# A change to a kernel

A Trainium2 kernel in Tile for eight cores. Each change is traced through the code before it is run; then its result is given, and at the end why.

## The inputs

From the reference program:

~~~python
D_MODEL = 1024
BATCH = 1
SEQ = 256
DEPTH = 2
HEAD_DIM = 64
A_HEADS = 8
B_HEADS = 4
C_HEADS = 4
A_WIDTH = A_HEADS * HEAD_DIM
B_WIDTH = B_HEADS * HEAD_DIM
C_WIDTH = C_HEADS * HEAD_DIM
MIX_WIDTH = A_WIDTH + B_WIDTH + C_WIDTH
MOBA_BLOCK = 256
MOBA_TOPK = 3
MOBA_QCHUNK = 128
RET_CHUNK = 256
MLSTM_CHUNK = 128
PAD_MULT = 256
CONV_K = 4
RMS_EPS = 1e-6
HEAD_NORM_EPS = 1e-5
ROPE_BASE = 10000.0
SPLIT_SIZES = [A_WIDTH] * 4 + [B_WIDTH] * 4 + [C_WIDTH] * 5 + [C_HEADS, C_HEADS]
N_IN = sum(SPLIT_SIZES)
kernel_name = "hymba_style_moba_retention_mlstm_trunk"
_drawn_inputs = setup_float32
def setup_float32(seed: int = 0) -> dict:
    key = jax.random.key(0)
    ks = jax.random.split(key, 12)
    f32 = jnp.float32
    x = jax.random.normal(ks[0], (BATCH, SEQ, D_MODEL), f32)
    norm_w = 1.0 + 0.02 * jax.random.normal(ks[1], (DEPTH, D_MODEL), f32)
    w_in = jax.random.normal(ks[2], (DEPTH, D_MODEL, N_IN), f32) * D_MODEL ** -0.5
    conv_w = jax.random.normal(ks[3], (DEPTH, CONV_K, 2 * C_WIDTH), f32) * CONV_K ** -0.5
    conv_b = 0.02 * jax.random.normal(ks[4], (DEPTH, 2 * C_WIDTH), f32)
    i_bias = 0.1 * jax.random.normal(ks[5], (DEPTH, C_HEADS), f32)
    f_bias = jnp.linspace(3.0, 6.0, C_HEADS, dtype=f32)[None, :] + 0.1 * jax.random.normal(ks[6], (DEPTH, C_HEADS), f32)
    gate_bias = jnp.concatenate([i_bias, f_bias], axis=-1)
    ret_norm_w = 1.0 + 0.02 * jax.random.normal(ks[7], (DEPTH, B_WIDTH), f32)
    mlstm_norm_w = 1.0 + 0.02 * jax.random.normal(ks[8], (DEPTH, C_WIDTH), f32)
    w_out = jax.random.normal(ks[9], (DEPTH, MIX_WIDTH, D_MODEL), f32) * MIX_WIDTH ** -0.5
    final_norm_w = 1.0 + 0.02 * jax.random.normal(ks[10], (D_MODEL,), f32)
    return {"x": x, "norm_w": norm_w, "w_in": w_in, "conv_w": conv_w, "conv_b": conv_b,
            "gate_bias": gate_bias, "ret_norm_w": ret_norm_w, "mlstm_norm_w": mlstm_norm_w,
            "w_out": w_out, "final_norm_w": final_norm_w}
def setup_float32(seed=0):
    import zlib
    import numpy as np
    out = dict(_drawn_inputs(seed))
    spreads = {}
    factors = {'conv_b': 5.166, 'ret_norm_w': 5.813, 'mlstm_norm_w': 7.318, 'final_norm_w': 2.912}
    for name, (base, spread) in spreads.items():
        noise = np.random.default_rng([zlib.crc32(name.encode()), seed]).standard_normal(out[name].shape)
        drawn = base * np.exp(spread * noise) if base else spread * noise
        out[name] = __import__('jax').numpy.asarray(drawn.astype(out[name].dtype))
    for name, factor in factors.items():
        out[name] = (out[name] * factor).astype(out[name].dtype)
    return out
def setup_inputs():
    return {k: jnp.asarray(v).astype(jnp.bfloat16) for k, v in setup_float32(0).items()}
~~~

## The kernel

This version passes the check below.

~~~python
import math
import numpy as np
import concourse.bass as bass
from concourse import mybir
BF = mybir.dt.bfloat16
F32 = mybir.dt.float32
ALU = mybir.AluOpType
ACTF = mybir.ActivationFunctionType
AX = mybir.AxisListType
GROUPS = [list(range(8))]
NEG = -1.0e30
def input_shard_spec():
    eight = ("core_a", "core_b", "hbm")
    return {"w_out": (None, None, eight), "final_norm_w": (eight,)}
def _tables():
    cb = np.zeros((8, 128, 512), np.float32)
    fl = np.zeros((8, 128, 12), np.float32)
    theta = 1.0 / (10000.0 ** np.linspace(0.0, 1.0, 32))
    ang = np.arange(256)[None, :] * theta[:, None]
    cos, sin = np.cos(ang), np.sin(ang)
    cos64 = np.concatenate([cos, cos], 0)
    sin64 = np.concatenate([sin, -sin], 0)
    for r in range(8):
        slope = 2.0 ** (-(r + 1))
        fl[r, 64, 8:12] = (-slope, 0.0, 0.0, 1.0)
        fl[r, 65, 8:12] = (0.0, 1.0, slope, 0.0)
        if r < 4:
            cb[r, :, 0:256] = np.concatenate([cos64, cos64], 0)
            cb[r, :, 256:512] = np.concatenate([sin64, sin64], 0)
            fl[r, :, 1] = 1.0
            fl[r, :, 3] = 20.0
            fl[r, :, 7] = math.log(2.0 ** (5.0 + r) - 1.0)
        else:
            fl[r, :, 0] = 1.0
            fl[r, :, 2] = 0.5
            fl[r, :, 5] = 2.0
    return cb, fl
def kernel(tc, ins, outs):
    import ml_dtypes
    nc = tc.nc
    x, w_in, w_out = ins["x"], ins["w_in"], ins["w_out"]
    out = outs[0]
    V, S, G, T = nc.vector, nc.scalar, nc.gpsimd, nc.tensor
    cb_np, fl_np = _tables()
    cb_d = nc.inline_tensor(cb_np.astype(ml_dtypes.bfloat16), name="cb_tab")
    fl_d = nc.inline_tensor(fl_np, name="fl_tab")
    ENG = mybir.EngineType
    with (
        tc.sbuf_pool(name="const", bufs=1) as cp,
        tc.sbuf_pool(name="work", bufs=2) as wp,
        tc.psum_pool(name="psum", bufs=1) as pp,
        tc.manual_schedule(engines={ENG.PE, ENG.DVE, ENG.Activation, ENG.SP}),
    ):
        def bank(i, dt=F32):
            return pp.tile([128, 512 if dt == F32 else 1024], dt, name=f"bank{i}", tag=f"bank{i}")
        xs = [cp.tile([128, 1024], BF, name=f"xs{b}") for b in range(2)]
        nrow = cp.tile([16, 128], BF, name="nrow")
        crow = cp.tile([16, 128], BF, name="crow")
        fl = cp.tile([128, 12], F32, name="fl")
        gb8 = cp.tile([128, 2, 8], BF, name="gb8")
        fw = cp.tile([128, 128], BF, name="fw")
        cb = cp.tile([128, 512], BF, name="cb")
        xown = cp.tile([128, 2, 128], BF, name="xown")
        Wt = [cp.tile([128, 8, 584], BF, name=f"w{l}") for l in range(2)]
        Wo = [cp.tile([128, 8, 128], BF, name=f"wo{l}") for l in range(2)]
        wv = [w_in[l].rearrange("(k p) n -> p k n", p=128) for l in range(2)]
        wgr = [cp.tile([128, 8, 8], BF, name=f"wgr{l}") for l in range(2)]
        crowf = cp.tile([16, 512], BF, name="crowf")
        onesf = cp.tile([128, 128], F32, name="onesf")
        V.memset(onesf[:], 1.0)
        zrow = cp.tile([128, 256], F32, name="zrow")
        V.memset(zrow[:], 0.0)
        onesb = cp.tile([128, 256], BF, name="onesb")
        V.memset(onesb[:], 1.0)
        hrow = cp.tile([4, 256], BF, name="hrow")
        V.memset(crow[:], 0.0)
        identf = cp.tile([128, 128], F32, name="identf")
        G.affine_select(out=identf[:], in_=onesf[:], pattern=[[1, 128]], compare_op=ALU.is_equal, fill=0.0, base=0, channel_multiplier=-1)
        tri = cp.tile([128, 128], BF, name="tri")
        G.affine_select(out=tri[:], in_=onesb[:, 0:128], pattern=[[1, 128]], compare_op=ALU.is_ge, fill=0.0, base=0, channel_multiplier=-1)
        ntri = cp.tile([128, 128], BF, name="ntri")
        G.tensor_scalar(out=ntri[:], in0=tri[:], scalar1=-1.0, scalar2=1.0, op0=ALU.mult, op1=ALU.mult)
        nones = cp.tile([128, 128], BF, name="nones")
        V.memset(nones[:], -1.0)
        cmask = cp.tile([128, 128], BF, name="cmask")
        G.affine_select(out=cmask[:], in_=zrow[:, 0:128], pattern=[[-1, 128]], compare_op=ALU.is_ge, fill=NEG, base=0, channel_multiplier=1)
        iot = cp.tile([128, 256], F32, name="iot")
        G.iota(iot[64:66, :], pattern=[[1, 256]], base=0, channel_multiplier=0, allow_small_or_imprecise_dtypes=True)
        qkx = [cp.tile([66, 256], BF, name=f"qkx{h}") for h in range(2)]
        maskE = cp.tile([128, 128], F32, name="maskE")
        G.affine_select(out=maskE[:], in_=zrow[:, 0:128], pattern=[[1, 128]], compare_op=ALU.is_ge, fill=1.0e30, base=0, channel_multiplier=-1)
        def piece(l, c0, off, n=64):
            nc.sync.dma_start(out=Wt[l][:, :, c0:c0 + n], in_=wv[l][:, :, off if isinstance(off, slice) else bass.ds(off, n)])
        def load_wo(l):
            for h in range(2):
                nc.sync.dma_start(out=Wo[l][64 * h:64 * h + 64], in_=w_out[l, 512 * h:512 * h + 512, :].rearrange("(r p) n -> p r n", p=64))
        nc.sync.dma_start(out=xs[0][:], in_=x[0, 0:128, :])
        spid = nc.sync.partition_id()
        S.dma_start(out=nrow[:], in_=ins["norm_w"].rearrange("l (k p) -> (l k) p", p=128))
        S.dma_start(out=xs[1][:], in_=x[0, 128:256, :])
        S.preload_act_table_set("natural_log_exp_and_others")
        st = spid // 4
        ubase = nc.sync.snap(spid * 64 + st * 768 + 2048)
        piece(0, 128, ubase)
        nc.sync.dma_start(out=fl[:], in_=fl_d[bass.ds(spid, 1)].rearrange("o p n -> p (o n)"))
        nc.sync.dma_start(out=gb8[:], in_=ins["gate_bias"][:, :].unsqueeze(0).to_broadcast([128, 2, 8]))
        with nc.allow_non_contiguous_dma(reason="gate columns"):
            nc.sync.dma_start(out=wgr[0][:], in_=wv[0][:, :, 4352:4360])
        piece(0, 192, ubase + 256)
        G.dma_start(out=crowf[0:8, :], in_=ins["conv_w"].rearrange("l j c -> (l j) c"))
        G.dma_start(out=crowf[8:10, :], in_=ins["conv_b"][:, :])
        ugate = nc.sync.snap(spid * 64 + st * 1024 + 2816)
        abase = nc.sync.snap(spid * 64)
        vpid = nc.vector.partition_id()
        vc = nc.vector.snap(vpid % 4)
        vc64 = nc.vector.snap((vpid % 4) * 64)
        vn1 = nc.vector.snap(vpid + 8)
        G.dma_start(out=hrow[0:2, :], in_=ins["ret_norm_w"][:, :])
        G.dma_start(out=hrow[2:4, :], in_=ins["mlstm_norm_w"][:, :])
        nc.sync.dma_start(out=cb[:], in_=cb_d[bass.ds(spid, 1)].rearrange("o p n -> p (o n)"))
        piece(0, 0, abase)
        piece(0, 64, abase + 512)
        piece(0, 448, ubase + 512)
        piece(0, 512, ubase + 768)
        piece(0, 384, abase + 1024)
        piece(0, 320, ugate)
        piece(0, 256, abase + 1536)
        load_wo(0)
        nc.sync.dma_start(out=xown[:], in_=x[0].rearrange("(b p) d -> p b d", p=128)[:, :, bass.ds(spid * 128, 128)])
        def warm(n, cols=256):
            wps = bank(7)
            for _ in range(n):
                T.matmul(wps[:, 0:cols], lhsT=onesb[:, 0:128], rhs=onesb[:, 0:cols], start=True, stop=True)
        eps6 = cp.tile([128, 1], F32, name="eps6")
        V.memset(eps6[:], 1e-6)
        eps5 = cp.tile([128, 1], F32, name="eps5")
        V.memset(eps5[:], 1e-5)
        yU = cp.tile([128, 2, 128], F32, name="yU")
        V.memset(yU[:], 0.0)
        pexp = cp.tile([128, 2], F32, name="pexp")
        V.memset(pexp[:], -0.5)
        pbs = [cp.tile([128, 260], BF, name=f"pb{l}") for l in range(2)]
        for l in range(2):
            V.memset(pbs[l][:, 0:4], 0.0)
        vt = [cp.tile([128, 2, 130], BF, name=f"v{l}") for l in range(2)]
        identb = cp.tile([128, 128], BF, name="identb")
        V.tensor_copy(identb[:], identf[:])
        ident = identb[:]
        permb = cp.tile([128, 128], BF, name="permb")
        pv = permb[:].rearrange("p (g h c) -> p g h c", g=2, h=2)
        iv = identf[:].rearrange("p (g h c) -> p g h c", g=2, h=2)
        V.tensor_copy(pv[:, :, 0, :], iv[:, :, 1, :])
        V.tensor_copy(pv[:, :, 1, :], iv[:, :, 0, :])
        perm = permb[:]
        warm(8)
        ncp = bank(6, BF)
        T.transpose(ncp[:, 0:16], nrow[:, :], ident[0:16, 0:16])
        ncol = cp.tile([128, 16], F32, name="ncol")
        V.tensor_copy(ncol[:], ncp[:, 0:16])
        hT0 = cp.tile([128, 8, 256], BF, name="hT0")
        ss0 = cp.tile([128, 2], F32, name="ss0")
        tps = [[(bank(2, BF), 0), (bank(3, BF), 4)], [(bank(4, BF), 0), (bank(5, BF), 4), (bank(1, BF), 6)]]
        for b in range(2):
            junk = wp.tile([128, 1024], BF, name="junk")
            S.activation(junk[:], xs[b][:], ACTF.Square, accum_out=ss0[:, b:b + 1])
        def tp(b, k, n=1):
            p, k0 = [g for g in tps[b] if g[1] <= k][-1]
            return p[:, (k - k0) * 128:(k - k0 + n) * 128]
        def tposes(b):
            for k in range(8):
                T.transpose(tp(b, k), xs[b][:, k * 128:(k + 1) * 128], ident)
        def evac(b, k0, k1):
            V.tensor_tensor(out=hT0[:, k0:k1, b * 128:(b + 1) * 128], in0=tp(b, k0, k1 - k0).rearrange("p (k t) -> p k t", t=128),
                            in1=ncol[:, k0:k1].unsqueeze(2).to_broadcast([128, k1 - k0, 128]), op=ALU.mult)
        def evac_act(b, k):
            S.activation(hT0[:, k, b * 128:(b + 1) * 128], tp(b, k), ACTF.Copy, scale=ncol[:, k:k + 1])
        def wgate(l):
            V.tensor_scalar(out=Wt[l][:, :, 576:578], in0=wgr[l][:].rearrange("p k (a c) -> p k a c", a=2)[:, :, :, bass.ds(vc, 1)].rearrange("p k a c -> p k (a c)"), scalar1=fl[:, 0:1], scalar2=None, op0=ALU.mult)
        def rs_from(dst, src, eps, scale):
            S.activation(dst, src, ACTF.Ln, bias=eps[:], scale=scale)
            S.activation(dst, dst, ACTF.Exp, scale=-0.5)
        gb = cp.tile([128, 2, 2], F32, name="gb")
        dg = cp.tile([128, 2, 5, 128], BF, name="dg")
        ccol = cp.tile([128, 10], F32, name="ccol")
        cols = cp.tile([128, 16], F32, name="cols")
        nw1 = cp.tile([128, 1], F32, name="nw1")
        hwu = cp.tile([128, 2], F32, name="hwu")
        hcol = cp.tile([128, 4], F32, name="hcol")
        hsel = cp.tile([4, 128], BF, name="hsel")
        V.memset(hsel[:, 0:64], 0.0)
        tposes(0)
        evac(0, 0, 4)
        tposes(1)
        evac(0, 4, 8)
        warm(6)
        rc0 = cp.tile([128, 2], F32, name="rc0")
        evac_act(1, 6)
        S.activation(rc0[:], ss0[:], ACTF.Ln, bias=eps6[:], scale=1.0 / 1024.0)
        evac_act(1, 7)
        S.activation(rc0[:], rc0[:], ACTF.Exp, scale=-0.5)
        evac(1, 0, 4)
        wgate(0)
        evac(1, 4, 6)
        RB0 = cp.tile([128, 256], F32, name="RB0")
        tab = cp.tile([128, 2, 256], BF, name="tab")
        def diags(l, js):
            for j in js:
                c = ccol[:, 8 + l:9 + l] if j == 4 else ccol[:, 4 * l + j:4 * l + j + 1]
                G.tensor_scalar(out=dg[:, l, j, :], in0=ident, scalar1=c, scalar2=1.0, op0=ALU.mult, op1=ALU.mult)
        def dgv(l, js):
            for j in js:
                c = ccol[:, 8 + l:9 + l] if j == 4 else ccol[:, 4 * l + j:4 * l + j + 1]
                V.tensor_scalar(out=dg[:, l, j, :], in0=ident, scalar1=c, scalar2=None, op0=ALU.mult)
        def mktab(l):
            V.tensor_scalar(out=tab[:, l, :], in0=cb[:, 0:256], scalar1=ccol[:, 4 * l + 3:4 * l + 4], scalar2=None, op0=ALU.add)
        def consts_b():
            h2 = wp.tile([128, 2], F32, name="h2")
            G.tensor_scalar(out=hwu[:], in0=hcol[:, 0:2], scalar1=fl[:, 1:2], scalar2=0.5, op0=ALU.mult, op1=ALU.mult)
            G.tensor_scalar(out=h2[:], in0=hcol[:, 2:4], scalar1=fl[:, 0:1], scalar2=0.5, op0=ALU.mult, op1=ALU.mult)
            G.tensor_tensor(out=hwu[:], in0=hwu[:], in1=h2[:], op=ALU.add)
        def make_layer(l, hT, RB, rc):
            w = Wt[l]
            t = {}
            B2 = [128, 2, 64]
            def sb(name, shape, dt=F32):
                t[name] = wp.tile(shape, dt, name=name)
                return t[name]
            def proj(dst, c0, ks=range(8)):
                for k in ks:
                    T.matmul(dst, lhsT=w[:, k, c0:c0 + 128], rhs=hT[:, k, :], start=(k == 0), stop=(k == 7))
            def gates(b):
                t[f"gp{b}"] = bank(3 if b else 0)
                for k in range(8):
                    T.matmul(t[f"gp{b}"][:, 0:2], lhsT=hT[:, k, b * 128:(b + 1) * 128], rhs=w[:, k, 576:578], start=(k == 0), stop=(k == 7))
            def if2(b):
                if b == 0:
                    sb("if2", [128, 2, 2])
                V.scalar_tensor_tensor(out=t["if2"][:, b, :], in0=t[f"gp{b}"][:, 0:2], scalar=rc[:, b:b + 1], in1=gb[:, l, :], op0=ALU.mult, op1=ALU.add)
            def af():
                i = t["if2"]
                af = sb("af", [128, 2])
                V.scalar_tensor_tensor(out=af[:], in0=i[:, :, 1], scalar=-1.0, in1=i[:, :, 1], op0=ALU.mult, op1=ALU.max)
                S.activation(af[:], af[:], ACTF.Exp, scale=-1.0)
                S.activation(af[:], af[:], ACTF.Ln, bias=1.0)
            def set0():
                S.preload_act_table_set("exp_and_others")
            def set6():
                S.preload_act_table_set("natural_log_exp_and_others")
            def ihl():
                h = sb("ih", [128, 2, 2], BF)
                V.tensor_copy(h[:, 0, :], t["if2"][:, :, 0])
                V.tensor_tensor(out=h[:, 1, :], in0=t["if2"][:, :, 0], in1=h[:, 0, :], op=ALU.subtract)
            def lf():
                h, f = sb("lh", [128, 2, 2], BF), sb("lf", [128, 2])
                V.scalar_tensor_tensor(out=h[:, 0, :], in0=t["if2"][:, :, 1], scalar=0.0, in1=t["af"][:], op0=ALU.min, op1=ALU.subtract)
                V.scalar_tensor_tensor(out=f[:], in0=t["if2"][:, :, 1], scalar=0.0, in1=t["af"][:], op0=ALU.min, op1=ALU.subtract)
            def lf2():
                V.tensor_tensor(out=t["lh"][:, 1, :], in0=t["lf"][:], in1=t["lh"][:, 0, :], op=ALU.subtract)
            def abi():
                t["ab"] = p = bank(4)
                for b in range(2):
                    for j in range(2):
                        T.matmul(p[:, b * 128:(b + 1) * 128], lhsT=t["ih"][:, j, b:b + 1].to_broadcast([128, 128]), rhs=ident, start=(j == 0 and b == 0), stop=False)
            def abf():
                p, h = t["ab"], t["lh"]
                for j in range(2):
                    last = j == 1
                    T.matmul(p[:, 0:128], lhsT=h[:, j, 0:1].to_broadcast([128, 128]), rhs=ntri[:], start=False, stop=False)
                    T.matmul(p[:, 128:256], lhsT=h[:, j, 0:1].to_broadcast([128, 128]), rhs=nones[:], start=False, stop=False)
                    T.matmul(p[:, 128:256], lhsT=h[:, j, 1:2].to_broadcast([128, 128]), rhs=ntri[:], start=False, stop=last)
            def fp():
                t["fp"] = p = bank(0)
                h = t["lh"]
                for j in range(2):
                    T.matmul(p[:, 0:2], lhsT=tri[:], rhs=h[:, j, :], start=(j == 0), stop=False)
                for j in range(2):
                    T.matmul(p[:, 1:2], lhsT=onesb[:, 0:128], rhs=h[:, j, 0:1], start=False, stop=(j == 1))
            def ac():
                V.tensor_tensor(out=sb("ac", [128, 2])[:], in0=t["if2"][:, :, 0], in1=t["fp"][:, 0:2], op=ALU.subtract)
            def fc():
                V.tensor_scalar(out=sb("fc", [128, 2])[:], in0=t["fp"][:, 0:2], scalar1=-1.0, scalar2=math.log(2.0), op0=ALU.mult, op1=ALU.add)
            def scan():
                V.tensor_tensor_scan(out=sb("mx", [128, 384])[:, 0:256], data0=t["ab"][:, 0:256], data1=zrow[:], initial=0.0, op0=ALU.max, op1=ALU.max)
            def mrow():
                h = sb("mh", [1, 2, 256], BF)
                S.copy(h[:, 0, :], t["mx"][0:1, 0:256])
                G.tensor_tensor(out=h[:, 1, :], in0=t["mx"][0:1, 0:256], in1=h[:, 0, :], op=ALU.subtract)
            def mp():
                t["mp"] = p = bank(7)
                for b in range(2):
                    for j in range(2):
                        T.matmul(p[:, b:b + 1], lhsT=t["mh"][:, j, b * 128:(b + 1) * 128], rhs=onesb[0:1, 0:1], start=(b == 0 and j == 0), stop=(b == 1 and j == 1))
            def masks():
                mx = t["mx"]
                V.tensor_tensor(out=mx[:, 256:384], in0=mx[:, 128:256], in1=maskE[:], op=ALU.add)
                G.tensor_tensor(out=mx[:, 0:128], in0=mx[:, 0:128], in1=maskE[:], op=ALU.add)
            def exps():
                et = sb("et", [128, 384])
                S.activation(et[:, 256:384], t["mx"][:, 256:384], ACTF.Exp, bias=t["ac"][:, 1:2], scale=-1.0)
                S.activation(et[:, 0:256], t["mx"][:, 0:256], ACTF.Exp, bias=t["ac"][:, 0:1], scale=-1.0)
            def flo():
                f = sb("flo", [128, 2])
                for b in range(2):
                    S.activation(f[:, b:b + 1], t["mp"][:, b:b + 1], ACTF.Exp, scale=-1.0, bias=t["fc"][:, b:b + 1])
            def pu(ks):
                if 0 in ks:
                    t["pu"] = bank(1)
                proj(t["pu"][:, 0:256], 128, ks)
            def pb():
                V.tensor_tensor(out=pbs[l][:, 4:260], in0=t["pu"][:, 0:256], in1=RB[:], op=ALU.mult)
            def upre():
                t["up"] = p = bank(3)
                T.matmul(p[:, 0:256], lhsT=dg[:, l, 4, :], rhs=onesb[:, 0:256], start=True, stop=False)
            def conv3():
                p = t["up"]
                for j in range(3 if l else 4):
                    T.matmul(p[:, 0:256], lhsT=dg[:, l, j, :], rhs=pbs[l][:, 1 + j:257 + j], start=False, stop=False)
            def conv():
                p = t["up"]
                T.matmul(p[:, 0:256], lhsT=ident, rhs=t["pc"][:], start=False, stop=False)
                T.matmul(p[:, 0:256], lhsT=perm, rhs=t["psn"][:], start=False, stop=True)
            def eu():
                S.activation(sb("eu", [128, 256])[:], t["up"][:, 0:256], ACTF.Tanh, bias=fl[:, 3:4], scale=fl[:, 2:3])
            def quku():
                V.scalar_tensor_tensor(out=sb("qu", [64, 256], BF)[:], in0=t["eu"][0:64], scalar=1.0, in1=t["up"][0:64, 0:256], op0=ALU.add, op1=ALU.mult)
                V.scalar_tensor_tensor(out=sb("ku", [64, 256], BF)[:], in0=t["eu"][64:128], scalar=1.0, in1=t["up"][64:128, 0:256], op0=ALU.add, op1=ALU.mult)
            def su():
                t["su"] = p = bank(0)
                T.matmul(p[:, 0:256], lhsT=t["ku"][:, 0:128], rhs=t["qu"][:], start=True, stop=True)
                T.matmul(p[:, 256:384], lhsT=t["ku"][:, 128:256], rhs=t["qu"][:, 128:256], start=True, stop=True)
            def pa(ks):
                if 0 in ks:
                    t["pa"] = bank(5)
                proj(t["pa"][:, 0:256], 0, ks)
            def qa():
                t["qa"] = qkx[0]
                V.scalar_tensor_tensor(out=t["qa"][0:64, :], in0=t["pa"][0:64, 0:256], scalar=0.125, in1=RB[0:64, :], op0=ALU.mult, op1=ALU.mult)
            def ka():
                t["ka"] = qkx[1]
                V.tensor_tensor(out=t["ka"][0:64, :], in0=t["pa"][64:128, 0:256], in1=RB[64:128, :], op=ALU.mult)
            def sam():
                t["sa"] = p = bank(1)
                T.matmul(p[:, 0:128], lhsT=ident, rhs=cmask[:], start=True, stop=False)
                T.matmul(p[:, 256:384], lhsT=ident, rhs=cmask[:], start=False, stop=False)
            def sa():
                p, q, k = t["sa"], t["qa"], t["ka"]
                T.matmul(p[:, 0:128], lhsT=q[:, 0:128], rhs=k[:, 0:128], start=False, stop=False)
                for i in range(2):
                    T.matmul(p[:, 128 + 128 * i:256 + 128 * i], lhsT=q[:, 128:256], rhs=k[:, 128 * i:128 * i + 128], start=False, stop=(i == 1))
            def nm():
                n = sb("nm", [128, 2])
                V.tensor_reduce(out=n[:, 0:1], in_=t["sa"][:, 0:128], axis=AX.X, op=ALU.max, negate=True)
                V.tensor_reduce(out=n[:, 1:2], in_=t["sa"][:, 128:384], axis=AX.X, op=ALU.max, negate=True)
            def pm():
                p, s = sb("pm", [128, 384], BF), sb("sm", [128, 2])
                S.activation(p[:, 0:128], t["sa"][:, 0:128], ACTF.Exp, bias=t["nm"][:, 0:1], accum_out=s[:, 0:1])
                S.activation(p[:, 128:384], t["sa"][:, 128:384], ACTF.Exp, bias=t["nm"][:, 1:2], accum_out=s[:, 1:2])
            def ptp():
                t["ptp"] = p = bank(5, BF)
                for i in range(3):
                    T.transpose(p[:, i * 128:(i + 1) * 128], t["pm"][:, i * 128:(i + 1) * 128], ident)
            def pt():
                S.copy(sb("pt", [128, 384], BF)[:], t["ptp"][:, 0:384])
            def tok(b, ks=range(8)):
                if 0 in ks:
                    t[f"tk{b}"] = bank(6 if b else 2)
                for k in ks:
                    T.matmul(t[f"tk{b}"][:, 0:192], lhsT=hT[:, k, b * 128:(b + 1) * 128], rhs=w[:, k, 384:576], start=(k == 0), stop=(k == 7))
            def tok0a():
                tok(0, range(5))
            def tok0b():
                tok(0, range(5, 8))
            def pc():
                V.tensor_tensor(out=sb("pc", [128, 256], BF)[:], in0=pbs[l][:, 4:260], in1=tab[:, l, :] if l else cb[:, 0:256], op=ALU.mult)
            def psn():
                (G if l else V).tensor_tensor(out=sb("psn", [128, 256], BF)[:], in0=pbs[l][:, 4:260], in1=cb[:, 256:512], op=ALU.mult)
            def vv(b):
                S.activation(vt[l][:, b, 0:128], t[f"tk{b}"][:, 0:128], ACTF.Copy, scale=rc[:, b:b + 1])
            def vvv(b):
                V.tensor_scalar(out=vt[l][:, b, 0:128], in0=t[f"tk{b}"][:, 0:128], scalar1=rc[:, b:b + 1], scalar2=None, op0=ALU.mult)
            def arc():
                G.tensor_scalar(out=sb("arc", [128, 2])[:], in0=rc[:], scalar1=fl[:, 2:3], scalar2=1.0, op0=ALU.mult, op1=ALU.mult)
                G.tensor_scalar(out=sb("hrc", [128, 2])[:], in0=rc[:], scalar1=0.5, scalar2=1.0, op0=ALU.mult, op1=ALU.mult)
            def eo(b):
                if b == 0:
                    sb("eo", [128, 2, 64])
                S.activation(t["eo"][:, b, :], t[f"tk{b}"][:, 128:192], ACTF.Tanh, bias=fl[:, 3:4], scale=t["arc"][:, b:b + 1])
            def wm():
                V.scalar_tensor_tensor(out=sb("wm", [128, 384], BF)[:], in0=t["su"][:, 0:384], scalar=0.03125, in1=t["et"][:], op0=ALU.mult, op1=ALU.mult)
            def ou():
                t["ou"] = p = bank(4)
                m, v = t["wm"], vt[l]
                T.matmul(p[:, 0:65], lhsT=m[:, 0:128], rhs=v[:, 0, 64:129], start=True, stop=True)
                T.matmul(p[:, 66:131], lhsT=m[:, 128:256], rhs=v[:, 0, 64:129], start=True, stop=False)
                T.matmul(p[:, 66:131], lhsT=m[:, 256:384], rhs=v[:, 1, 64:129], start=False, stop=True)
            def hh1():
                ouv = t["ou"][:, 0:132].rearrange("p (b c) -> p b c", b=2)
                dd, d1 = sb("dd", [128, 2]), sb("d1", [128, 2])
                V.tensor_tensor(out=d1[:], in0=ouv[:, :, 64], in1=t["flo"][:], op=ALU.max)
                h = sb("hh", B2)
                V.scalar_tensor_tensor(out=h[:], in0=t["eo"][:], scalar=1.0, in1=ouv[:, :, 0:64], op0=ALU.add, op1=ALU.mult)
                V.scalar_tensor_tensor(out=dd[:], in0=ouv[:, :, 64], scalar=-1.0, in1=d1[:], op0=ALU.mult, op1=ALU.max)
                G.tensor_tensor(out=dd[:], in0=dd[:], in1=dd[:], op=ALU.mult)
            def hh2a():
                h = t["hh"]
                bs, mv, q4 = sb("bs", [128, 2, 6]), sb("mv", [128, 2, 2]), sb("q4", [128, 2])
                for b in range(2):
                    V.bn_stats(out=bs[:, b, :], in_=h[:, b, :])
                for b in range(2):
                    V.bn_aggr(out=mv[:, b, :], in_=bs[:, b, :])
            def hh2b():
                mv, q4 = t["mv"], t["q4"]
                V.scalar_tensor_tensor(out=q4[:], in0=t["dd"][:], scalar=1e-5, in1=mv[:, :, 1], op0=ALU.mult, op1=ALU.add)
                nmr = sb("nmr", [128, 2])
                V.scalar_tensor_tensor(out=nmr[:], in0=mv[:, :, 0], scalar=-1.0, in1=rc[:], op0=ALU.mult, op1=ALU.mult)
                rq = sb("rq", [128, 2])
                G.tensor_tensor(out=rq[:], in0=q4[:], in1=pexp[:], op=ALU.pow)
            def rqa():
                V.reciprocal(t["sm"][:], t["sm"][:])
                V.tensor_tensor(out=sb("rqa", [128, 2])[:], in0=rc[:], in1=t["sm"][:], op=ALU.mult)
            def oa():
                t["oa"] = p = bank(0)
                q, v = t["pt"], vt[l]
                T.matmul(p[:, 0:64], lhsT=q[:, 0:128], rhs=v[:, 0, 0:64], start=True, stop=True)
                T.matmul(p[:, 64:128], lhsT=q[:, 128:256], rhs=v[:, 0, 0:64], start=True, stop=False)
                T.matmul(p[:, 64:128], lhsT=q[:, 256:384], rhs=v[:, 1, 0:64], start=False, stop=True)
            def gg(b):
                t[f"gg{b}"] = p = bank(3 if b else 2)
                for k in range(8):
                    T.matmul(p[:, 0:128], lhsT=hT[:, k, b * 128:(b + 1) * 128], rhs=w[:, k, 256:384], start=(k == 0), stop=(k == 7))
            def eg(b):
                if b == 0:
                    sb("eg", [128, 2, 128])
                S.activation(t["eg"][:, b, :], t[f"gg{b}"][:, 0:128], ACTF.Tanh, scale=t["hrc"][:, b:b + 1])
            def sg(b):
                if b == 0:
                    sb("sg", [128, 2, 128])
                V.scalar_tensor_tensor(out=t["sg"][:, b, :], in0=t["eg"][:, b, :], scalar=1.0, in1=t[f"gg{b}"][:, 0:128], op0=ALU.add, op1=ALU.mult)
            def ya():
                y = sb("yA", B2, BF)
                for b in range(2):
                    V.scalar_tensor_tensor(out=y[:, b, :], in0=t["oa"][:, 64 * b:64 * b + 64], scalar=t["rqa"][:, b:b + 1], in1=t["sg"][:, b, 0:64], op0=ALU.mult, op1=ALU.mult)
            def hm():
                h = sb("hm", B2)
                for b in range(2):
                    S.activation(h[:, b, :], t["hh"][:, b, :], ACTF.Identity, bias=t["nmr"][:, b:b + 1], scale=rc[:, b:b + 1])
            def yu():
                for b in range(2):
                    V.scalar_tensor_tensor(out=yU[:, b, 64:128], in0=t["hm"][:, b, :], scalar=t["rq"][:, b:b + 1], in1=t["sg"][:, b, 64:128], op0=ALU.mult, op1=ALU.mult)
            def yma():
                yp = [bank(1, BF), bank(4, BF)]
                for b in range(2):
                    T.transpose(yp[b][0:64, 0:128], t["yA"][:, b, :], ident)
                    S.activation(yma_[l][b][:], yp[b][0:64, 0:128], ACTF.Copy, scale=0.5)
            def ymu():
                yp = [bank(5), bank(6)]
                for b in range(2):
                    T.transpose(yp[b][:, 0:128], yU[:, b, :], identf[:])
                S.activation(ymu_[l][0][64:128, :], yp[0][64:128, 0:128], ACTF.Copy, scale=hwu[64:128, l:l + 1])
                V.tensor_scalar(out=ymu_[l][1][64:128, :], in0=yp[1][64:128, 0:128], scalar1=hwu[64:128, l:l + 1], scalar2=None, op0=ALU.mult)
            env = dict(locals())
            env["warm"] = warm
            return lambda names: [env[n.split(":")[0]](*([eval(n.split(":")[1])] if ":" in n else [])) for n in names.split()] and t
        yma_ = [[cp.tile([64, 128], BF, name=f"yma{l}{b}") for b in range(2)] for l in range(2)]
        ymu_ = [[cp.tile([128, 128], BF, name=f"ymu{l}{b}") for b in range(2)] for l in range(2)]
        yas = [cp.tile([128, 8, 256], BF, name=f"yas{l}") for l in range(2)]
        def split_gather(l):
            def run():
                y = yas[l]
                dst = [y[0:64, :, 0:128], y[0:64, :, 128:256], y[64:128, :, 0:128], y[64:128, :, 128:256]]
                src = [yma_[l][0][:], yma_[l][1][:], ymu_[l][0][64:128, :], ymu_[l][1][64:128, :]]
                with tc.collective(replica_groups=GROUPS, shared_outs=dst, sems=4) as cc:
                    incs = [cc.remote_dma_broadcast_einops(dst[i], src[i], remote_sem=cc.sems[i], repeat="R p f -> S p R f") for i in range(4)]
                    for i in range(4):
                        cc.wait_inc(cc.sems[i], incs[i], acquire=[dst[i]])
                return y
            return run
        def gather(dst, src):
            with tc.collective(replica_groups=GROUPS, shared_outs=[dst], sems=1) as cc:
                (recv,) = cc.sems
                inc = cc.remote_dma_broadcast_einops(dst, src, remote_sem=recv, repeat="R p f -> S p R f")
                cc.wait_inc(recv, inc, acquire=[dst])
        def w2_piece(i, held=False):
            if i == 0:
                with nc.allow_non_contiguous_dma(reason="gate columns"):
                    nc.sync.dma_start(out=wgr[1][:], in_=wv[1][:, :, 4352:4360])
                return
            v1 = [(128, ubase), (192, ubase + 256), (448, ubase + 512), (512, ubase + 768), (384, abase + 1024), (0, abase), (64, abase + 512), (320, ugate), (256, abase + 1536)][i - 1]
            if held is not False:
                V.tensor_copy(Wt[1][64:128, 0, v1[0]:v1[0] + 2], held)
            piece(1, *v1)
        for i in range(6):
            w2_piece(i)
        def rc_split(rc, l):
            h = cp.tile([128, 2, 2], BF, name=f"rch{l}")
            def hi():
                V.tensor_copy(h[:, 0, :], rc[:])
            def lo():
                V.tensor_tensor(out=h[:, 1, :], in0=rc[:], in1=h[:, 0, :], op=ALU.subtract)
            return h, hi, lo
        def rb_mm(h):
            rb = bank(6)
            for b in range(2):
                for j in range(2):
                    T.matmul(rb[:, b * 128:(b + 1) * 128], lhsT=h[:, j, b:b + 1].to_broadcast([128, 128]), rhs=ident, start=(j == 0), stop=(j == 1))
            return rb
        rch0, rhi0, rlo0 = rc_split(rc0, 0)
        L = make_layer(0, hT0, RB0, rc0)
        def mkgb(l):
            V.scalar_tensor_tensor(out=gb[:, l, :], in0=gb8[:, l, :].rearrange("p (a c) -> p a c", a=2)[:, :, bass.ds(vc, 1)].rearrange("p a c -> p (a c)"), scalar=fl[:, 0:1], in1=fl[:, 6:8], op0=ALU.mult, op1=ALU.add)
        L("gates:0 gates:1")
        mkgb(0)
        rhi0()
        L("if2:0")
        rlo0()
        L("pu:range(8) if2:1 af")
        rb = rb_mm(rch0)
        V.tensor_copy(crow[0:10, 0:64], crowf[0:10, bass.ds(vc64, 64)])
        V.tensor_copy(crow[0:10, 64:128], crowf[0:10, 256:512][:, bass.ds(vc64, 64)])
        S.copy(RB0[:], rb[:, 0:256])
        L("ihl")
        ccp = bank(2, BF)
        T.transpose(ccp[:, 0:16], crow[:, :], ident[0:16, 0:16])
        L("abi warm:3 lf set0")
        V.tensor_scalar(out=ccol[:], in0=ccp[:, 0:10], scalar1=fl[:, 0:1], scalar2=None, op0=ALU.mult)
        diags(0, (4, 0))
        for h in range(2):
            G.tensor_scalar(out=qkx[h][64:66, :], in0=iot[64:66, :], scalar1=fl[64:66, 8 + 2 * h:9 + 2 * h], scalar2=fl[64:66, 9 + 2 * h:10 + 2 * h], op0=ALU.mult, op1=ALU.add)
        for l in range(2):
            for b in range(2):
                G.tensor_copy(vt[l][:, b, 128:129], fl[:, 5:6])
        L("lf2")
        V.tensor_copy(hsel[:, 64:128], hrow[:, bass.ds(vc64, 64)])
        L("pb arc abf fp")
        dgv(0, (1, 2, 3))
        L("pc psn scan upre conv3 conv")
        hcp = bank(2, BF)
        T.transpose(hcp[:, 16:20], hsel[:, :], ident[0:4, 0:4])
        L("pa:range(8) ac fc")
        V.tensor_copy(hcol[:], hcp[:, 16:20])
        L("masks")
        consts_b()
        L("eu exps mrow quku qa ka tok0a su tok0b sam sa mp tok:1 wm")
        L("nm vv:0 eo:0 flo vvv:1")
        mkgb(1)
        V.tensor_copy(nw1[:], ncol[:, bass.ds(vn1, 1)])
        L("pm eo:1 gg:0 ou ptp gg:1 hh1 hh2a rqa hh2b eg:0 pt eg:1 hm sg:0 oa sg:1 ya warm:5")
        ga = split_gather(0)
        L("yma yu ymu set6 warm:9")
        for i in (6, 7):
            w2_piece(i, ymu_[0][1][64:128, 0:2])
        mktab(1)
        wgate(1)
        dgv(1, (4, 0, 1, 2))
        ya0 = ga()
        x1p = [bank(0), bank(2)]
        for b in range(2):
            T.matmul(x1p[b][:, 0:128], lhsT=xown[:, b, :], rhs=ident, start=True, stop=False)
        for b in range(2):
            for r in range(8):
                T.matmul(x1p[b][:, 0:128], lhsT=Wo[0][:, r, :], rhs=ya0[:, r, b * 128:(b + 1) * 128], start=False, stop=(r == 7))
        x1n = [cp.tile([128, 128], BF, name=f"x1n{b}") for b in range(2)]
        x1m = cp.tile([128, 256], BF, name="x1m")
        sq = cp.tile([128, 256], BF, name="sq")
        for b in range(2):
            if b:
                V.tensor_scalar(out=x1n[b][:], in0=x1p[b][:, 0:128], scalar1=nw1[:], scalar2=None, op0=ALU.mult)
            else:
                S.activation(x1n[b][:], x1p[b][:, 0:128], ACTF.Copy, scale=nw1[:])
            S.activation(sq[:, b * 128:(b + 1) * 128], x1p[b][:, 0:128], ACTF.Square)
        warm(4)
        sp_ = bank(6)
        for b in range(2):
            T.matmul(sp_[:, b:b + 1], lhsT=sq[:, b * 128:(b + 1) * 128], rhs=onesb[:, 0:1], start=True, stop=True)
        warm(3)
        ssm = cp.tile([128, 2], F32, name="ssm")
        V.tensor_copy(ssm[:], sp_[:, 0:2])
        for b in range(2):
            V.tensor_copy(x1m[:, b * 128:(b + 1) * 128], x1p[b][:, 0:128])
        hT1 = cp.tile([128, 8, 256], BF, name="hT1")
        ssa = cp.tile([128, 8, 2], F32, name="ssa")
        with tc.collective(replica_groups=GROUPS, shared_outs=[hT1[:], ssa[:]], sems=3) as cc:
            incs = []
            for b in range(2):
                incs.append(cc.remote_dma_broadcast_einops(hT1[:, :, b * 128:(b + 1) * 128], x1n[b][:], remote_sem=cc.sems[b], repeat="R p f -> S p R f"))
            inc2 = cc.remote_dma_broadcast_einops(ssa[:], ssm[:], remote_sem=cc.sems[2], repeat="R p f -> S p R f")
            cc.wait_inc(cc.sems[0], incs[0], acquire=[hT1[:, :, 0:128]])
            cc.wait_inc(cc.sems[1], incs[1], acquire=[hT1[:, :, 128:256]])
            cc.wait_inc(cc.sems[2], inc2, acquire=[ssa[:]])
        ss1 = cp.tile([128, 2], F32, name="ss1")
        L = None
        V.tensor_reduce(out=ss1[:], in_=ssa[:].rearrange("p r b -> p b r"), axis=AX.X, op=ALU.add)
        rc1 = cp.tile([128, 2], F32, name="rc1")
        rs_from(rc1[:], ss1[:], eps6, 1.0 / 1024.0)
        RB1 = cp.tile([128, 256], F32, name="RB1")
        rch1, rhi1, rlo1 = rc_split(rc1, 1)
        L = make_layer(1, hT1, RB1, rc1)
        L("gates:0 tok:0 gates:1 pu:range(5)")
        L("if2:0")
        rhi1()
        L("if2:1")
        rlo1()
        L("af")
        rb = rb_mm(rch1)
        L("pu:range(5,8) ihl")
        for i in (8, 9):
            w2_piece(i, hT1[64:128, 0, 128:130])
        V.tensor_copy(Wo[1][0:64, 0, 0:2], hT1[0:64, 0, 128:130])
        load_wo(1)
        nc.sync.dma_start(out=fw[:], in_=ins["final_norm_w"][:].unsqueeze(0).to_broadcast([128, 128]))
        S.copy(RB1[:], rb[:, 0:256])
        L("set0 lf lf2 pb abi abf fp arc vv:0 eo:0 pa:range(8) psn scan pc ac fc masks mrow qa ka upre conv3 conv eu exps tok:1 sam sa mp quku flo su gg:0 vv:1 eo:1 nm wm warm:2 ou gg:1 pm eg:0 ptp eg:1 hh1 hh2a rqa hh2b warm:5 pt hm oa sg:0 sg:1 ya warm:4")
        ga = split_gather(1)
        L("yma yu ymu set6 warm:5")
        ya1 = ga()
        op = [bank(0), bank(2)]
        om = [cp.tile([128, 128], BF, name=f"om{b}") for b in range(2)]
        oss = [cp.tile([128, 1], F32, name=f"oss{b}") for b in range(2)]
        oma = [cp.tile([128, 8, 128], BF, name=f"oma{b}") for b in range(2)]
        osa = [cp.tile([128, 8, 1], F32, name=f"osa{b}") for b in range(2)]
        for b in range(2):
            T.matmul(op[b][:, 0:128], lhsT=x1m[:, b * 128:(b + 1) * 128], rhs=ident, start=True, stop=False)
        for b in range(2):
            for r in range(8):
                T.matmul(op[b][:, 0:128], lhsT=ya1[:, r, b * 128:(b + 1) * 128], rhs=Wo[1][:, r, :], start=False, stop=(r == 7))
        junk3 = wp.tile([128, 128], F32, name="junk3")
        for b in range(2):
            S.activation(junk3[:], op[b][:, 0:128], ACTF.Square, accum_out=oss[b][:])
            V.tensor_tensor(out=om[b][:], in0=op[b][:, 0:128], in1=fw[:], op=ALU.mult)
        with tc.collective(replica_groups=GROUPS, shared_outs=[oma[0][:], oma[1][:], osa[0][:], osa[1][:]], sems=4) as cc:
            dsts = (osa[0], oma[0], osa[1], oma[1])
            incs = [cc.remote_dma_broadcast_einops(d[:], m[:], remote_sem=cc.sems[i], repeat="R p f -> S p R f") for i, (d, m) in enumerate(zip(dsts, (oss[0], om[0], oss[1], om[1])))]
            for i, d in enumerate(dsts):
                cc.wait_inc(cc.sems[i], incs[i], acquire=[d[:]])
        st_ = cp.tile([128, 2], F32, name="st")
        fin = cp.tile([128, 2, 1024], BF, name="fin")
        def rstd(b):
            V.tensor_reduce(out=st_[:, b:b + 1], in_=osa[b][:].rearrange("p r o -> p o r"), axis=AX.X, op=ALU.add)
            rs_from(st_[:, b:b + 1], st_[:, b:b + 1], eps6, 1.0 / 1024.0)
        def emit(b, c0, c1, e):
            V.tensor_scalar(out=fin[:, b, 128 * c0:128 * c1], in0=oma[b][:, c0:c1].rearrange("p r d -> p (r d)"), scalar1=st_[:, b:b + 1], scalar2=None, op0=ALU.mult)
            e.dma_start(out=out[0, b * 128:(b + 1) * 128, 128 * c0:128 * c1], in_=fin[:, b, 128 * c0:128 * c1])
        rstd(0)
        rstd(1)
        emit(0, 0, 2, nc.sync)
        emit(0, 2, 8, S)
        emit(1, 0, 4, nc.sync)
        emit(1, 4, 8, S)
~~~

## The check

Each version is built for the chip and then run in the instruction-level simulator with its race detector on. The run must end, and the outputs must be finite and agree with the reference within bounds. A version can fail by a data race, a semaphore race, a deadlock, NaN or inf, wrong values, a read of memory that it has not written, or a refusal by the build. The simulator fills memory that was never written with NaN and refuses most reads of bytes that still belong to an earlier tile. Tile gives a tile its slot at its first write; tiles of one tag take their slots in the order in which the code first writes them, while other ready work may be reordered; a deadlock over slots is found when the kernel is built.

## Change 1, to the kernel above

~~~diff
--- before.py
+++ after.py
@@ -159,7 +159,7 @@
         V.tensor_copy(ncol[:], ncp[:, 0:16])
         hT0 = cp.tile([128, 8, 256], BF, name="hT0")
         ss0 = cp.tile([128, 2], F32, name="ss0")
-        tps = [[(bank(2, BF), 0), (bank(3, BF), 4)], [(bank(4, BF), 0), (bank(5, BF), 4), (bank(1, BF), 6)]]
+        tps = [[(bank(0, BF), 0), (bank(2, BF), 2), (bank(3, BF), 5)], [(bank(4, BF), 0), (bank(5, BF), 3), (bank(1, BF), 6)]]
         for b in range(2):
             junk = wp.tile([128, 1024], BF, name="junk")
             S.activation(junk[:], xs[b][:], ACTF.Square, accum_out=ss0[:, b:b + 1])
@@ -188,19 +188,23 @@
         hcol = cp.tile([128, 4], F32, name="hcol")
         hsel = cp.tile([4, 128], BF, name="hsel")
         V.memset(hsel[:, 0:64], 0.0)
+        def mkgb(l):
+            V.scalar_tensor_tensor(out=gb[:, l, :], in0=gb8[:, l, :].rearrange("p (a c) -> p a c", a=2)[:, :, bass.ds(vc, 1)].rearrange("p a c -> p (a c)"), scalar=fl[:, 0:1], in1=fl[:, 6:8], op0=ALU.mult, op1=ALU.add)
         tposes(0)
-        evac(0, 0, 4)
+        evac(0, 0, 2)
+        evac(0, 2, 5)
         tposes(1)
-        evac(0, 4, 8)
+        evac(0, 5, 8)
         warm(6)
         rc0 = cp.tile([128, 2], F32, name="rc0")
         evac_act(1, 6)
         S.activation(rc0[:], ss0[:], ACTF.Ln, bias=eps6[:], scale=1.0 / 1024.0)
         evac_act(1, 7)
         S.activation(rc0[:], rc0[:], ACTF.Exp, scale=-0.5)
-        evac(1, 0, 4)
+        evac(1, 0, 3)
         wgate(0)
-        evac(1, 4, 6)
+        mkgb(0)
+        evac(1, 3, 6)
         RB0 = cp.tile([128, 256], F32, name="RB0")
         tab = cp.tile([128, 2, 256], BF, name="tab")
         def diags(l, js):
@@ -367,9 +371,9 @@
                 for k in ks:
                     T.matmul(t[f"tk{b}"][:, 0:192], lhsT=hT[:, k, b * 128:(b + 1) * 128], rhs=w[:, k, 384:576], start=(k == 0), stop=(k == 7))
             def tok0a():
-                tok(0, range(5))
+                tok(0, range(3))
             def tok0b():
-                tok(0, range(5, 8))
+                tok(0, range(3, 8))
             def pc():
                 V.tensor_tensor(out=sb("pc", [128, 256], BF)[:], in0=pbs[l][:, 4:260], in1=tab[:, l, :] if l else cb[:, 0:256], op=ALU.mult)
             def psn():
@@ -506,41 +510,37 @@
             return rb
         rch0, rhi0, rlo0 = rc_split(rc0, 0)
         L = make_layer(0, hT0, RB0, rc0)
-        def mkgb(l):
-            V.scalar_tensor_tensor(out=gb[:, l, :], in0=gb8[:, l, :].rearrange("p (a c) -> p a c", a=2)[:, :, bass.ds(vc, 1)].rearrange("p a c -> p (a c)"), scalar=fl[:, 0:1], in1=fl[:, 6:8], op0=ALU.mult, op1=ALU.add)
-        L("gates:0 gates:1")
-        mkgb(0)
+        L("gates:0 gates:1 pu:range(3)")
         rhi0()
+        V.tensor_copy(crow[0:10, 0:64], crowf[0:10, bass.ds(vc64, 64)])
         L("if2:0")
         rlo0()
-        L("pu:range(8) if2:1 af")
-        rb = rb_mm(rch0)
-        V.tensor_copy(crow[0:10, 0:64], crowf[0:10, bass.ds(vc64, 64)])
         V.tensor_copy(crow[0:10, 64:128], crowf[0:10, 256:512][:, bass.ds(vc64, 64)])
-        S.copy(RB0[:], rb[:, 0:256])
-        L("ihl")
+        L("if2:1 af")
         ccp = bank(2, BF)
         T.transpose(ccp[:, 0:16], crow[:, :], ident[0:16, 0:16])
-        L("abi warm:3 lf set0")
+        rb = rb_mm(rch0)
+        S.copy(RB0[:], rb[:, 0:256])
+        L("pu:range(3,8) set0")
         V.tensor_scalar(out=ccol[:], in0=ccp[:, 0:10], scalar1=fl[:, 0:1], scalar2=None, op0=ALU.mult)
+        L("ihl abi upre")
+        dgv(0, (1, 2, 3))
+        L("lf")
         diags(0, (4, 0))
         for h in range(2):
             G.tensor_scalar(out=qkx[h][64:66, :], in0=iot[64:66, :], scalar1=fl[64:66, 8 + 2 * h:9 + 2 * h], scalar2=fl[64:66, 9 + 2 * h:10 + 2 * h], op0=ALU.mult, op1=ALU.add)
         for l in range(2):
             for b in range(2):
                 G.tensor_copy(vt[l][:, b, 128:129], fl[:, 5:6])
-        L("lf2")
         V.tensor_copy(hsel[:, 64:128], hrow[:, bass.ds(vc64, 64)])
-        L("pb arc abf fp")
-        dgv(0, (1, 2, 3))
-        L("pc psn scan upre conv3 conv")
+        L("lf2 pb arc abf fp pc psn scan conv3 conv")
         hcp = bank(2, BF)
         T.transpose(hcp[:, 16:20], hsel[:, :], ident[0:4, 0:4])
         L("pa:range(8) ac fc")
         V.tensor_copy(hcol[:], hcp[:, 16:20])
         L("masks")
         consts_b()
-        L("eu exps mrow quku qa ka tok0a su tok0b sam sa mp tok:1 wm")
+        L("eu exps mrow quku qa ka su tok0a sam sa tok0b mp tok:1 wm")
         L("nm vv:0 eo:0 flo vvv:1")
         mkgb(1)
         V.tensor_copy(nw1[:], ncol[:, bass.ds(vn1, 1)])
~~~

### Trace

1. The diff, hunk by hunk.
 - `tps`: block 0 now uses banks 0, 2, 3 with starts 0, 2, 5. Block 1 uses banks 4, 5, 1 with starts 0, 3, 6.
 - `mkgb` is defined earlier. The evacuations become `evac(0, 0, 2)`, `evac(0, 2, 5)`, `evac(0, 5, 8)`, `evac(1, 0, 3)`, `evac(1, 3, 6)`, and `mkgb(0)` is placed between the last two.
 - `tok0a` and `tok0b` split the k range at 3 instead of 5 (bank 2).
 - Layer 0 opening: `pu` is split at k=3 (bank 1), the `crow` copies move up, the `ccp` transpose (bank 2) goes before `rb_mm` (bank 6), and `set0` and the `ccol` write move. `upre` (bank 3, reads `dg`) moves up behind `abi`, `dgv(0, (1, 2, 3))` moves up, and `lf` follows it ahead of `diags(0, (4, 0))`.
 - `su` (bank 0) now precedes both halves of `tok` 0, and `tok0b` follows `sa`.

2. Transposes by hand. `tp(b, k)` takes the last group whose start is at most k.
 - Block 0: k=0,1 go to bank 0 columns 0..255; k=2,3,4 to bank 2 columns 0..383; k=5,6,7 to bank 3 columns 0..383.
 - `evac(0, 0, 2)`, `evac(0, 2, 5)` and `evac(0, 5, 8)` each stay in one group.
 - Block 1: k=0..2 in bank 4, k=3..5 in bank 5, k=6,7 in bank 1. `evac(1, 0, 3)` and `evac(1, 3, 6)` match, and `evac_act` takes 6 and 7.
 - All of k=0..7 of `hT0` is written for both blocks. The widest group is 384 bf16, or 768 bytes, inside a 2 KiB bank. The indices close.

3. Does bank 0 collide with another tile? Its next owner is `gates(0)`, `t[f"gp{b}"] = bank(3 if b else 0)`, first written after `evac(0, 0, 2)`, the last reader of the earlier tile. Bank 6 holds `ncp`, untouched by `tps`. Tag order is bank0: tps, gp0, fp, su; each earlier tile has its readers ahead of the next first write (`if2:0` before `fp`; `ac fc` before `su`). It closes.

4. `mkgb(0)` reads `gb8`, `fl` and the register `vc`. Both loads are issued near the start, `vc` is snapped before this point, and `gb` is declared before the moved definition. `if2` reads `gb[:, 0, :]` afterwards. This closes.

5. Split `pu`. `pu:range(3)` creates bank 1 and k=0 starts the group; `pu:range(3,8)` continues it and k=7 stops it. Between them run `T.transpose(ccp...)` in bank 2 and `rb_mm` in bank 6. The Trainium skill's PSUM page limits a start's clearing to the bank that holds its output, so the open sum in bank 1 survives. Bank 1's earlier tile was read by `evac_act(1, 6)` and `evac_act(1, 7)` before this.

6. `crow`: `V.memset(crow[:], 0.0)` fills all 16 rows; the two copies write rows 0..9 before `T.transpose(ccp[:, 0:16], crow[:, :], ...)`. `ccp` takes bank 2 after `evac(0, 2, 5)`. `ccol` is written from `ccp` before `dgv` and `diags` use it. `rch0` has `hi` and `lo` written before `rb_mm(rch0)`. All close.

7. `abi` needs `t["ih"]`, written by `ihl` just ahead. It opens bank 4, last read by `evac(1, 0, 3)`. `abf` continues it after `lf` and `lf2` have written `lh`. `lf` needs `if2` and `af`, and both exist. `set0` comes after the Exp and Ln of `af`; `lf` itself runs on the Vector engine. This closes.

8. Moved `upre`: who writes its operand first? The matmul is `T.matmul(p[:, 0:256], lhsT=dg[:, l, 4, :], rhs=onesb[:, 0:256], start=True, stop=False)` with l=0, so it reads `dg[:, 0, 4, :]`. The writers of that slice are `diags` or `dgv` called with 4 in `js` and l=0.
 - New code order: `L("ihl abi upre")`, then `dgv(0, (1, 2, 3))`, then `L("lf")`, then `diags(0, (4, 0))`.
 - `dgv(0, (1, 2, 3))` writes slices 1, 2, 3 only, and also comes after `upre`.
 - `dgv(1, (4, 0, 1, 2))` writes l=1 and comes much later.
 - There is no memset of `dg`; its only earlier line is `dg = cp.tile([128, 2, 5, 128], BF, name="dg")`, which writes nothing.
 So slice 4 has no write ahead of the read, and at that point the whole tile has had none.

9. Could reordering rescue it? `diags` is on GpSimd, which is not among the manually scheduled engines. Dependencies are tracked from the traced order, however: the read in `upre` precedes the write in `diags`, so the pair is a write after a read, and the write is held behind the matmul. No schedule can bring the bias diagonal to `upre` first. In the kernel before the change, `diags(0, (4, 0))` stood well ahead of `upre`, which supplied the operand.

10. What the read meets: slice 4 of `dg` has had no write yet. Nothing has put data in those bytes under that name; they are unwritten, or another tile's if the slot were shared. This is a read of unwritten memory, and NaN from the bias matmul would follow if it ran on. Whether the build objects to the unwritten operand first is not shown in the printed lines.

11. The remaining places.
 - `conv3` reads slices 0..3 after both `dgv(0, (1, 2, 3))` and `diags(0, (4, 0))`. Bank 3 for `upre` follows `if2:1`, the last reader of `gp1`. The group stays open across `lf` to `conv` with no other start in bank 3.
 - `tok0a`, `range(3)`, starts bank 2 after `hcp` was copied to `hcol`; `tok0b`, `range(3, 8)`, ends it. `sam` and `sa` in bank 1 stand between, a different bank.
 - `su` reads `qu` and `ku` from `quku`, ahead of it. `wm` comes later still.
 - Layer 1 also uses the new `tok` helpers only through `tok:1` and `tok:0`, so it is unaffected. Its `upre` follows `dgv(1, (4, 0, 1, 2))`.

12. Weighing. The bank regrouping, the split groups and the moved copies hold. The one fault is in step 8, and it holds on every schedule because program order itself puts the read first. The forecast is a failure by a read of `dg[:, 0, 4, :]` before it is written; a build refusal or a NaN report is a less likely form of the same fault.

Verdict before the run: it reads memory that it has not written, or goes out of bounds (chance of passing: 3 in 100).

### Result

The version read memory that it had not written, or went out of bounds.

~~~text
concourse.bass_interp.WorkerFailure: Worker process crashed during simulation: 1 (exit code 1), 2 (exit code 1), 3 (exit code 1), 4 (exit code 1), 5 (exit code 1), 6 (exit code 1), 7 (exit code 1), 8 (exit code 1)
Worker 1 raised RuntimeError: Attempt to read data for sbuf tensor dg_222 (id: 51) accessed memory that's uninitialized
(The other workers' errors are in this exception's `raised`, and on stderr.)
~~~

## Trying a fix

Step 8 found this fault. The message's dg_222 is the tile dg: the moved upre reads dg[:, 0, 4, :] while diags(0, (4, 0)), its only writer, still follows. A repair has to write slice 4 after ccol and before upre; moving upre alone behind diags does that and keeps the other moves.

~~~diff
--- before.py
+++ after.py
@@ -524,8 +524,9 @@
         L("pu:range(3,8) set0")
         V.tensor_scalar(out=ccol[:], in0=ccp[:, 0:10], scalar1=fl[:, 0:1], scalar2=None, op0=ALU.mult)
-        L("ihl abi upre")
+        L("ihl abi")
         dgv(0, (1, 2, 3))
         L("lf")
         diags(0, (4, 0))
+        L("upre")
         for h in range(2):
             G.tensor_scalar(out=qkx[h][64:66, :], in0=iot[64:66, :], scalar1=fl[64:66, 8 + 2 * h:9 + 2 * h], scalar2=fl[64:66, 9 + 2 * h:10 + 2 * h], op0=ALU.mult, op1=ALU.add)
~~~

With upre traced after diags(0, (4, 0)), its matmul waits for the GpSimd write of slice 4, which needs only ccol and ident. It still stands before conv3 and after if2:1, so bank 3 and its start are in order. The Tensor queue meets no cycle: diags waits for nothing that follows upre. The rest of the change, closed by hand in the trace, has not run past this point, which leaves a small risk of a hidden second fault. Chance of passing: 88 in 100.

The patched version passed the check.

The run confirms that the read of slice 4 was the fault, and the check found no second one behind it; the patched version was not run on a chip. The patch cures the fault: the write now precedes `upre`. It gives up the place ahead of `dgv(0, (1, 2, 3))` and `lf` in the code, but neither of them nor `diags` issues a TensorE instruction, so `upre` still stands between `abi` and `abf`. Layer 1 needs no mending.

## Why change 1 failed

The deciding rule is that data must be traced as written before it is read; it comes from the terms of the check, the code and the message. Before the change, `diags(0, (4, 0))` stood ahead of `L("pc psn scan upre conv3 conv")`, which protected the read.

A chip would be harmed too (not run): the matmul would add whatever bytes lay there as the convolution bias of layer 0, in place of a diagonal of `conv_b` (on cores 0 to 3, where `fl[:, 0:1]` is 0, a diagonal of zeros).

The trace in hindsight. Step 8 decided it, and step 9 rightly excluded a rescue by reordering.

Step 3 is incomplete in "Tag order is bank0: tps, gp0, fp, su": the order goes on to `oa`, also `bank(0)`, then `x1p[0]`, layer 1's `gp0`, `fp`, `su`, `oa`, and `op[0]`.

Step 11 is false in "Layer 1 also uses the new `tok` helpers only through `tok:1` and `tok:0`": layer 1 calls `tok` with its full default range and neither `tok0a` nor `tok0b`, the only helpers changed.

The first result settles the doubt left open in step 10: the build accepted the operand and the simulator stopped at the read.

To carry over. When a matmul is hoisted to open an accumulation group early, find the writer of each slice of its operands, here `dg[:, 0, 4, :]`, and check that this writer still comes earlier in the code; a helper that writes other slices of the same tile does not count.
